# Hybrid gated-linear-attention and HGRN block with norms, projections and residual

A Trainium2 kernel in raw Bass, and a series of changes to it. Each change is traced through the code, then its result is given.

The kernel normalises 512 tokens, projects them through 14 column groups of `w_in`, runs four GLA heads and eight HGRN heads, then projects through four groups of `w_out`, adds the residual and normalises again. Each group of 512 columns arrives in eight pieces: sync loads them into two `raw` slots, scalar makes `w_hi`, vector makes `w_lo`, and tensor accumulates three products per row block into the four `main` banks. Head work is spread as tasks between the pieces, with scores and mean squares in `sc`, outputs in `po`, and key transposes and state updates in `st`. Many buffers are views of `feat`, `val` and `kd` that later stages reuse. Every hand-off rests on counting semaphores such as `lo_ok`, `piece_done`, `free`, `arg_ok` and `mix_lo`, and waits on the same engine's own increments stand where one instruction needs an earlier one finished.

## The inputs

The reference program's inputs, by name, type and shape:

~~~text
x: float32 [1, 512, 2048]
norm_w: float32 [1, 2048]
w_in: float32 [1, 2048, 7184]
gla_w_up: float32 [1, 16, 512]
gla_b_up: float32 [1, 512]
gla_norm_w: float32 [1, 1024]
hgrn_lb_logits: float32 [2, 1024]
hgrn_norm_w: float32 [1, 1024]
w_out: float32 [1, 2048, 2048]
final_norm_w: float32 [2048]
~~~

## The kernel

This version passes the check below.

~~~python
from contextlib import ExitStack
import concourse.bass as bass
from concourse import mybir
ALU = mybir.AluOpType
ACT = mybir.ActivationFunctionType
F32 = mybir.dt.float32
F32R = mybir.dt.float32r
U8 = mybir.dt.uint8
P = 128
T = 512
D = 2048
NT = T // P
KT = D // P
GLA_H, HG_H = 4, 8
LOWRANK = 16
TAU = 16.0
EPS = 1e-6
SCALE = float(P) ** -0.5
GW = 512
PK = 2
NP = KT // PK
RAW, SPL = 2, 4
LEAD = 3
C_GQ, C_GK, C_GV, C_GG = 0, 512, 1024, 2048
C_LR = 3072
C_HQ, C_HF, C_HI, C_HG = 3088, 4112, 5136, 6160
G_V, G_A, G_C, G_D, G_E, G_F, G_END = 0, 2, 4, 8, 10, 14, 18
HP = NP // 2
LNEXP = "natural_log_exp_and_others"
LV = [4, 8, 16, 32, 64]
NL = 1 + len(LV)
NEXP = 3 + len(LV) + 1
NARG = 3 + len(LV)
R_LOG, R_BUP, R_GNW, R_HNW, R_END = 0, 16, 20, 28, 36
T_HQ, T_HF, T_GA = 8, 16, 20
LN_SHIFT = 2
G_MIN = -50.0
LB_MIN = 2.0 ** -60
EXL = [None, 2, 3, 0, 1, 3]
LN2 = 0.6931471805599453
class Steps:
    def __init__(self, eng, sem, i=0, per=0):
        self.eng, self.sem, self.i, self.per, self.n = eng, sem, i, per, 0
    def __call__(self, ins):
        self.n += 1
        ins.then_inc(self.sem, 1)
        self.eng.wait_ge(self.sem, self.i * self.per + self.n)
        return ins
    def check(self):
        assert self.n == self.per, (self.sem, self.n)
def hymba_kernel(nc, x, norm_w, w_in, gla_w_up, gla_b_up, gla_norm_w, lb_logits, hgrn_norm_w, w_out,
                 final_norm_w, out):
    with ExitStack() as ctx:
        def sb(name, shape, dt=F32):
            return ctx.enter_context(nc.sbuf_tensor(name, shape, dt))
        def ps(name):
            return ctx.enter_context(nc.psum_tensor(name, [P, 512], F32))
        def sem(name):
            return ctx.enter_context(nc.semaphore(name))
        h_hi = sb("h_hi", [P, KT, T], F32R)
        h_lo = sb("h_lo", [P, KT, T], F32R)
        raw = sb("raw", [P, RAW, PK, GW])
        w_hi = sb("w_hi", [P, SPL, PK, GW], F32R)
        w_lo = sb("w_lo", [P, SPL, PK, GW], F32R)
        feat = sb("feat", [P, 24, T])
        val = sb("val", [P, NT, 1024])
        reset = sb("reset", [P, T], U8)
        bcum = sb("bcum", [P, T])
        gdec = sb("gdec", [P, T])
        ex = [sb(f"ex{i}", [P, T]) for i in range(4)]
        kl = [sb(f"kl{i}", [P, T]) for i in range(2)]
        ql = [sb("ql0", [P, T]), sb("ql1", [P, T // 2])]
        kd = sb("kd", [P, 3 * P])
        kdT = sb("kdT", [P, 3 * P])
        qe = [sb(f"qe{i}", [P, 3 * P]) for i in range(2)]
        att = sb("att", [P, T])
        state = sb("state", [P, 3 * P])
        vst = [sb(f"vst{i}", [P, NT, P]) for i in range(2)]
        sq = sb("sq", [P, T])
        mask0 = sb("mask0", [P, P], U8)
        lrw = sb("lrw", [P, KT, 2 * LOWRANK], F32R)
        maskl = [sb(f"mask{s}", [P, T // 2], U8) for s in LV]
        ones = sb("ones", [P, P])
        ident = sb("ident", [P, P])
        par = sb("par", [P, R_END])
        lb = sb("lb", [P, HG_H])
        oml = sb("oml", [P, HG_H])
        noml = sb("noml", [P, HG_H])
        cst = sb("cst", [P, 4])
        lbt = sb("lbt", [P, 2 * HG_H])
        dec = sb("dec", [P, 2])
        rsum = sb("rsum", [P, NT])
        rs = sb("rs", [P, 4 * NT])
        main = [ps(f"main{c}") for c in range(4)]
        sc = [ps("sc0"), ps("sc1")]
        po = ps("po")
        st = ps("st")
        side = [sc[0], sc[1], po, st]
        xin = feat[:, 0:16, :].rearrange("p (t a) n -> p t (a n)", t=NT)
        nwb = feat[:, 16:20, :].rearrange("p a n -> p (a n)")
        nrow = val[0:1, 0:2, :].rearrange("p a n -> p (a n)")
        mid = kd[:, 0:P]
        junk = feat[:, 20:24, :].rearrange("p a n -> p (a n)")
        lr_raw = bcum[:, 0:KT * LOWRANK].rearrange("p (k r) -> p k r", k=KT)
        lr = ex[0]
        wup = ex[1]
        prow = ex[3]
        y = [val[:, 0:2, :].rearrange("p a n -> p (a n)"), val[:, 2:4, :].rearrange("p a n -> p (a n)"),
             feat[:, 16:20, :].rearrange("p a n -> p (a n)"), feat[:, 20:24, :].rearrange("p a n -> p (a n)")]
        fnb = feat[:, 0:4, :].rearrange("p a n -> p (a n)")
        fjunk = feat[:, 4:5, :].rearrange("p a n -> p (a n)")
        x_in = [sem(f"x_in{t}") for t in range(NT)]
        nw_in = sem("nw_in")
        par_in = sem("par_in")
        lr_in = sem("lr_in")
        up_in = sem("up_in")
        raw_in = [sem(f"raw_in{s}") for s in range(RAW)]
        x2_in = sem("x2_in")
        fn_in = sem("fn_in")
        out_done = sem("out_done")
        consts = sem("consts")
        cst_ok = sem("cst_ok")
        a_step, v_step, p_step = sem("a_step"), sem("v_step"), sem("p_step")
        lb_arg, z_ok, k_ok, y_fn, ysum, yrt = (sem(n) for n in ("lb_arg", "z_ok", "k_ok", "y_fn", "ysum", "yrt"))
        mid_ok, ln_ok, s_step, norm_ok = sem("mid_ok"), sem("ln_ok"), sem("s_step"), sem("norm_ok")
        sc_seen = sem("sc_seen")
        xss = sem("xss")
        xn_ok = sem("xn_ok")
        xt_ps, xt_hi, xt_lo = sem("xt_ps"), sem("xt_hi"), sem("xt_lo")
        par_ps, par_ok = sem("par_ps"), sem("par_ok")
        lb_e = sem("lb_e")
        lrw_hi, lrw_ok, lr_ps, lr_ok, z_ps, z_abs = (sem(n) for n in ("lrw_hi", "lrw_ok", "lr_ps", "lr_ok", "z_ps", "z_abs"))
        hi_ok, lo_ok, piece_done = sem("hi_ok"), sem("lo_ok"), sem("piece_done")
        full = sem("full")
        free = [sem(f"free{c}") for c in range(4)]
        g_ok = sem("g_ok")
        gate_ok = sem("gate_ok")
        nb_ps, nb_ok, y_sq = sem("nb_ps"), sem("nb_ok"), sem("y_sq")
        arg_ok, exp_ok, kd_ok = sem("arg_ok"), sem("exp_ok"), sem("kd_ok")
        kT_ps, kT_ok, v_ok = sem("kT_ps"), sem("kT_ok"), sem("v_ok")
        lvl_ok, sc_ps, sc_ok = sem("lvl_ok"), sem("sc_ps"), sem("sc_ok")
        u_ps, s_ok, o_ps, sq_ok, ms_ps, rstd_ok = (sem(n) for n in ("u_ps", "s_ok", "o_ps", "sq_ok", "ms_ps", "rstd_ok"))
        mix_hi, mix_lo = sem("mix_hi"), sem("mix_lo")
        yss, yn = sem("yss"), sem("yn")
        def wait_bank(eng, G, c):
            if c < 3:
                eng.wait_ge(full, G * 3 + (c + 1))
            else:
                eng.wait_ge(piece_done, G * NP + NP)
        block = ctx.enter_context(nc.Block())
        @block.sync
        def _(sp):
            def group(src, col, G, pieces=range(NP)):
                for p in pieces:
                    n = NP * G + p
                    s = p % RAW
                    if not (isinstance(n, int) and n < RAW):
                        sp.wait_ge(lo_ok, n - RAW + 1)
                    rows = src[p * PK * P:(p + 1) * PK * P, bass.ds(col, GW)]
                    sp.dma_start(raw[:, s, :, :], rows.rearrange("(k p) n -> p k n", p=P)).then_inc(raw_in[s], 16)
            sp.dma_start(nrow, norm_w.rearrange("(o n) -> o n", o=1)).then_inc(nw_in, 16)
            group(w_in, C_GV, G_V)
            group(w_in, C_GV + GW, G_V + 1)
            with sp.Fori(0, 2) as i:
                group(w_in, i * GW + C_GQ, i + G_A)
            with sp.Fori(0, 2) as i:
                group(w_in, i * GW + C_HQ, i * 2 + G_C)
                group(w_in, i * GW + C_HF, i * 2 + (G_C + 1))
            with sp.Fori(0, 2) as i:
                group(w_in, i * GW + C_HI, i + G_D)
            with sp.Fori(0, 2) as i:
                group(w_in, i * GW + C_GG, i + G_E)
            with sp.Fori(0, 2) as i:
                group(w_in, i * GW + C_HG, i + (G_E + 2))
            group(w_out, 0, G_F, range(LEAD + 1))
            sp.wait_ge(mix_lo, KT)
            for t in range(NT):
                group(w_out, 0, G_F, [LEAD + 1 + t])
                sp.dma_start(y[t], x[t * P:(t + 1) * P, :]).then_inc(x2_in, 16)
            sp.dma_start(fnb, final_norm_w.partition_broadcast(P)).then_inc(fn_in, 16)
            with sp.Fori(0, 3) as i:
                group(w_out, i * GW + GW, i + (G_F + 1))
            for t in range(NT):
                sp.wait_ge(yn, t + 1)
                sp.dma_start(out[t * P:(t + 1) * P, D // 2:], y[t][:, D // 2:]).then_inc(out_done, 16)
            sp.wait_ge(out_done, 2 * 16 * NT)
        @block.gpsimd
        def _(pool):
            n = [0]
            def step(ins):
                n[0] += 1
                ins.then_inc(p_step, 1)
                pool.wait_ge(p_step, n[0])
            step(pool.memset(ones[:, :], 1.0))
            step(pool.memset(ident[:, :], 0.0))
            step(pool.affine_select(out=ident[:, :], in_=ident[:, :], compare_op=ALU.not_equal, fill=1.0, base=0,
                                    pattern=[[-1, P]], channel_multiplier=1))
            pool.sem_inc(consts, 1)
            step(pool.memset(reset[:, :], 1.0))
            step(pool.memset(reset[:, :].rearrange("p (c n) -> p c n", c=NT)[:, :, 0:1], 0.0))
            m = gdec[:, 0:P]
            step(pool.memset(m[:, :], 1.0))
            step(pool.affine_select(out=m[:, :], in_=m[:, :], compare_op=ALU.is_ge, fill=0.0, base=0,
                                    pattern=[[-4, P // 4], [0, 4]], channel_multiplier=1))
            step(pool.affine_select(out=m[:, :], in_=m[:, :], compare_op=ALU.is_ge, fill=0.0, base=0,
                                    pattern=[[4, P // 4], [1, 4]], channel_multiplier=-1))
            step(pool.tensor_copy(mask0[:, :], m[:, :]))
            for s, mk in zip(LV, maskl):
                m = gdec[:, 0:T // 2]
                step(pool.memset(m, 1.0))
                step(pool.affine_select(out=m, in_=m, compare_op=ALU.is_ge, fill=0.0, base=0,
                                        pattern=[[0, NT], [-2 * s, P // (2 * s)], [0, s]], channel_multiplier=1))
                step(pool.affine_select(out=m, in_=m, compare_op=ALU.is_ge, fill=0.0, base=s - 1,
                                        pattern=[[0, NT], [2 * s, P // (2 * s)], [0, s]], channel_multiplier=-1))
                step(pool.tensor_copy(mk[:, :], m))
            step(pool.memset(att[:, :], 0.0))
            step(pool.memset(kl[1][:, :], 0.0))
            pool.sem_inc(consts, 1)
        @block.tensor
        def _(pe):
            def products(p, c, tokens_stationary):
                s = p % SPL
                cs = slice(c * P, (c + 1) * P)
                for kk in range(PK):
                    k = p * PK + kk
                    if tokens_stationary:
                        pairs = [(h_hi[:, k, cs], w_hi[:, s, kk, :]), (h_hi[:, k, cs], w_lo[:, s, kk, :]),
                                 (h_lo[:, k, cs], w_hi[:, s, kk, :])]
                    else:
                        pairs = [(w_hi[:, s, kk, cs], h_hi[:, k, :]), (w_hi[:, s, kk, cs], h_lo[:, k, :]),
                                 (w_lo[:, s, kk, cs], h_hi[:, k, :])]
                    for j, (a, b) in enumerate(pairs):
                        mm = pe.matmul(main[c][:, :], a, b, start=(k == 0 and j == 0), stop=(k == KT - 1 and j == 2))
                if c == 3:
                    mm.then_inc(piece_done, 1)
                elif p == NP - 1:
                    mm.then_inc(full, 1)
            def group(G, tokens_stationary, tasks=None, pieces=range(NP), before=lambda p: None):
                tasks = tasks or {}
                for p in pieces:
                    before(p)
                    pe.wait_ge(lo_ok, G * NP + (p + 1))
                    for c in range(4):
                        if p == 0:
                            pe.wait_ge(free[c], G * 1)
                        products(p, c, tokens_stationary)
                        for f in tasks.get(4 * p + c, ()):
                            f()
            def by_tile(G, pieces, between=lambda p, c: None):
                for c in range(4):
                    for p in pieces:
                        if c == 0:
                            pe.wait_ge(lo_ok, G * NP + (p + 1))
                        products(p, c, True)
                        between(p, c)
            def head_tasks(H, X, nx, at):
                def transposes():
                    pe.wait_ge(kd_ok, H + 1)
                    for c in range(3):
                        mm = pe.transpose(st[:, c * P:(c + 1) * P], kd[:, c * P:(c + 1) * P], ident[:, :])
                    mm.then_inc(kT_ps, 1)
                def level(l):
                    def f():
                        pe.wait_ge(lvl_ok, H * NL + (l + 1))
                        if l >= 2:
                            pe.wait_ge(sc_ok, H * NL + (l - 1))
                        elif l == 0 and nx == 1:
                            pe.wait_ge(rstd_ok, H * 1)
                        w = P if l == 0 else P // 2
                        m = P // 2 if l == NL - 1 else P
                        for c in range(NT):
                            mm = pe.matmul(sc[l % 2][0:m, c * w:(c + 1) * w], kl[l % 2][:, c * P:c * P + m],
                                           ql[l % 2][:, c * w:(c + 1) * w], start=True, stop=True)
                        mm.then_inc(sc_ps, 1)
                    return f
                def update(xx):
                    def f():
                        if xx == 0:
                            pe.wait_ge(kT_ok, H + 1)
                        pe.wait_ge(v_ok, X + (xx + 1))
                        for c in range(3):
                            mm = pe.matmul(st[:, c * P:(c + 1) * P], kdT[:, c * P:(c + 1) * P], vst[vs(xx)][:, c, :],
                                           start=True, stop=True)
                        mm.then_inc(u_ps, 1)
                    return f
                def outputs(xx):
                    def f():
                        pe.wait_ge(sc_ok, H * NL + NL)
                        pe.wait_ge(s_ok, X + (xx + 1))
                        for c in range(NT):
                            cs = slice(c * P, (c + 1) * P)
                            mm = pe.matmul(po[:, cs], vst[vs(xx)][:, c, :], att[:, cs], start=True, stop=(c == 0))
                            if c:
                                mm = pe.matmul(po[:, cs], state[:, (c - 1) * P:c * P], qe[at["slot"]][:, (c - 1) * P:c * P],
                                               start=False, stop=True)
                        mm.then_inc(o_ps, 1)
                    return f
                def meansq(xx):
                    def f():
                        pe.wait_ge(sq_ok, X + (xx + 1))
                        mm = pe.matmul(sc[0][:, :], ones[:, :], sq[:, :], start=(xx == 0), stop=(xx == nx - 1))
                        if xx == nx - 1:
                            mm.then_inc(ms_ps, 1)
                    return f
                def vs(xx):
                    return xx if nx == 2 else at["slot"]
                todo = {}
                todo.setdefault(at["T"], []).append(transposes)
                for l in range(NL):
                    todo.setdefault(at["L"][l], []).append(level(l))
                for xx in range(nx):
                    todo.setdefault(at["U"][xx], []).append(update(xx))
                    todo.setdefault(at["O"][xx], []).append(outputs(xx))
                    todo.setdefault(at["M"][xx], []).append(meansq(xx))
                return todo
            pe.wait_ge(consts, 1)
            pe.wait_ge(nw_in, 16)
            for j in range(4):
                pe.matmul(main[j][:, :], ones[0:1, :], nrow[:, j * 512:(j + 1) * 512], start=True,
                          stop=True).then_inc(nb_ps, 1)
            def transposes(t):
                pe.wait_ge(xn_ok, t + 1)
                for j in range(4):
                    if t:
                        pe.wait_ge(xt_lo, 4 * (t - 1) + j + 1)
                    for k in range(4 * j, 4 * j + 4):
                        mm = pe.transpose(side[j][:, (k % 4) * P:(k % 4 + 1) * P], xin[:, t, k * P:(k + 1) * P], ident[:, :])
                    mm.then_inc(xt_ps, 1)
            def between(p, c):
                if p == 1 and c < 3:
                    transposes(c + 1)
                if p == HP - 1 and c < 3:
                    pe.wait_ge(xt_lo, 4 * (c + 2))
            def low_rank():
                pe.wait_ge(lrw_ok, 1)
                for k in range(KT):
                    pe.matmul(st[0:2 * LOWRANK, :], lrw[:, k, :], h_hi[:, k, :], start=(k == 0), stop=False)
                    mm = pe.matmul(st[0:2 * LOWRANK, :], lrw[:, k, :], h_lo[:, k, :], start=False, stop=(k == KT - 1))
                mm.then_inc(lr_ps, 1)
            def parameters():
                pe.wait_ge(par_in, 64)
                pe.transpose(po[:, 0:R_END], prow[0:R_END, 0:P], ident[0:R_END, 0:R_END]).then_inc(par_ps, 1)
            def decay_inputs():
                pe.wait_ge(lr_ok, 1)
                pe.wait_ge(up_in, 32)
                for h, bank in enumerate(side):
                    mm = pe.matmul(bank[:, :], wup[0:2 * LOWRANK, h * P:(h + 1) * P], lr[0:2 * LOWRANK, :],
                                   start=True, stop=True)
                    mm.then_inc(z_ps, 1)
            pe.wait_ge(nb_ok, 4)
            transposes(0)
            pe.wait_ge(xt_lo, 4)
            by_tile(0, range(HP), between)
            group(0, True, {31: [parameters]}, range(HP, NP))
            group(1, True, {8: [low_rank], 16: [decay_inputs]})
            with pe.Fori(0, 2) as i:
                group(i + G_A, False)
            gla_at = dict(slot=0, T=7, L=[9, 11, 12, 14, 15, 17], U=[13, 22], O=[19, 24], M=[21, 26])
            with pe.Fori(0, 2) as i:
                for a in range(2):
                    H = i * 2 + a
                    group(i * 2 + (G_C + a), False, head_tasks(H, H * 2, 2, gla_at))
            def hg_at(u):
                z = 16 * u
                return dict(slot=u, T=z, L=[z + q for q in (1, 2, 4, 6, 8, 9)], U=[z + 3], O=[z + 10], M=[z + 12])
            def hg_pair(m):
                return head_tasks(m + GLA_H, m + 8, 1, hg_at(0)) | head_tasks(m + (GLA_H + 1), m + 9, 1, hg_at(1))
            group(G_D, True)
            group(G_D + 1, True, hg_pair(0))
            with pe.Fori(0, 2) as i:
                group(i + G_E, False, hg_pair(i * 2 + 2))
            group(G_E + 2, False, hg_pair(6))
            group(G_E + 3, False)
            group(G_F, True, before=lambda p: pe.wait_ge(mix_lo, PK * (p + 1)))
            with pe.Fori(0, 2) as i:
                group(i + (G_F + 1), True)
            group(G_F + 3, True, pieces=range(HP))
            by_tile(G_F + 3, range(HP, NP))
        @block.scalar
        def _(act):
            step = Steps(act, a_step)
            def split(G, p):
                q = p + LEAD
                if isinstance(G, int) and G * NP + q >= G_END * NP:
                    return
                act.wait_ge(raw_in[q % RAW], G * (NP // RAW * 16) + 16 * (q // RAW + 1))
                if not (isinstance(G, int) and G * NP + q < SPL):
                    act.wait_ge(piece_done, G * NP + (q - SPL + 1))
                act.activation(w_hi[:, q % SPL, :, :], raw[:, q % RAW, :, :], ACT.Copy).then_inc(hi_ok, 1)
            def group(G, tasks, take, first=0):
                for p in range(NP):
                    if p >= first:
                        split(G, p)
                    for f in tasks.get(p, ()):
                        f()
                for c in range(4):
                    wait_bank(act, G, c)
                    take(c)
            def head(H, X, nx, slot, q_tile):
                def e(n_arg, dst, src, scale=1.0):
                    act.wait_ge(arg_ok, H * NARG + n_arg)
                    act.activation(dst, src, ACT.Exp, scale=scale).then_inc(exp_ok, 1)
                def decay():
                    m = X - 8
                    r = feat[:, m + T_HF, :]
                    act.activation(gdec[:, :], r, ACT.Ln, bias=lb[:, bass.ds(m, 1)],
                                   scale=oml[:, bass.ds(m, 1)]).then_inc(g_ok, 1)
                    act.activation(r, r, ACT.Identity, bias=oml[:, bass.ds(m, 1)],
                                   scale=noml[:, bass.ds(m, 1)]).then_inc(k_ok, 1)
                def early():
                    e(2, ex[2][:, 0:3 * P], ex[2][:, 0:3 * P])
                    e(2, ex[3][:, 0:3 * P], bcum[:, P:T])
                    e(3, ex[1][:, :], ex[0][:, :], -1.0)
                    e(3, ex[0][:, :], ex[0][:, :])
                def values():
                    for xx in range(nx):
                        col = (X + xx) * P if nx == 2 else (X - 8) * P
                        act.activation(vst[xx if nx == 2 else slot][:, :, :], val[:, :, bass.ds(col, P)],
                                       ACT.Copy).then_inc(v_ok, 1)
                def level(l):
                    def f():
                        e(3 + l, ex[EXL[l]][:, :], ex[EXL[l]][:, :])
                    return f
                def keys():
                    act.wait_ge(kT_ps, H + 1)
                    act.activation(kdT[:, :], st[:, 0:3 * P], ACT.Copy).then_inc(kT_ok, 1)
                def take(xx):
                    def f():
                        act.wait_ge(o_ps, X + (xx + 1))
                        act.activation(feat[:, q_tile + xx, :], po[:, :], ACT.Copy)
                        act.activation(sq[:, :], po[:, :], ACT.Square).then_inc(sq_ok, 1)
                    return f
                def rstd():
                    act.wait_ge(ms_ps, H + 1)
                    act.activation(sq[:, :], sc[0][:, :], ACT.Ln, bias=cst[:, 0:1],
                                   scale=2.0 ** -LN_SHIFT / (P * nx)).then_inc(ln_ok, 1)
                    act.wait_ge(ln_ok, H + 1)
                    act.activation(sq[:, :], sq[:, :], ACT.Exp, bias=cst[:, 1:2], scale=-0.5).then_inc(rstd_ok, 1)
                return dict(decay=decay, early=early, values=values, level=level, keys=keys, take=take, rstd=rstd)
            for t in range(NT):
                act.dma_start(xin[:, t, :], x[t * P:(t + 1) * P, :]).then_inc(x_in[t], 16)
            act.dma_start(prow[R_LOG:R_BUP, 0:P], lb_logits).then_inc(par_in, 16)
            act.dma_start(prow[R_BUP:R_GNW, 0:P], gla_b_up).then_inc(par_in, 16)
            act.dma_start(prow[R_GNW:R_HNW, 0:P], gla_norm_w).then_inc(par_in, 16)
            act.dma_start(prow[R_HNW:R_END, 0:P], hgrn_norm_w).then_inc(par_in, 16)
            act.dma_start(lr_raw, w_in[:, C_LR:C_LR + LOWRANK].rearrange("(k p) r -> p k r", p=P)).then_inc(lr_in, 16)
            for a in range(2):
                act.dma_start(wup[a * LOWRANK:(a + 1) * LOWRANK, :], gla_w_up).then_inc(up_in, 16)
            for j in range(4):
                act.wait_ge(nb_ps, j + 1)
                act.activation(nwb[:, j * 512:(j + 1) * 512], main[j][:, :], ACT.Copy).then_inc(nb_ok, 1)
            act.wait_ge(cst_ok, 1)
            def squares(t):
                act.wait_ge(x_in[t], 16)
                step(act.activation(junk, xin[:, t, :], ACT.Square, accum_out=rs[:, t:t + 1]))
                step(act.activation(rs[:, t:t + 1], rs[:, t:t + 1], ACT.Sqrt, bias=cst[:, 2:3], scale=1.0 / D))
                act.sem_inc(xss, 1)
            def highs(t):
                for j in range(4):
                    act.wait_ge(xt_ps, 4 * t + j + 1)
                    act.activation(h_hi[:, 4 * j:4 * j + 4, t * P:(t + 1) * P],
                                   side[j][:, :].rearrange("p (a n) -> p a n", a=4), ACT.Copy).then_inc(xt_hi, 1)
            squares(0)
            split(0, -3)
            split(0, -2)
            highs(0)
            squares(1)
            split(0, -1)
            split(0, 0)
            highs(1)
            squares(2)
            highs(2)
            squares(3)
            highs(3)
            act.wait_ge(lr_in, 16)
            step(act.activation(lrw[:, :, 0:LOWRANK], lr_raw, ACT.Copy))
            act.sem_inc(lrw_hi, 1)
            act.preload_act_table_set(LNEXP)
            def bounds():
                act.wait_ge(lb_arg, 1)
                step(act.activation(lbt[:, :], lbt[:, :], ACT.Exp))
                act.sem_inc(lb_e, 1)
            def low_rank():
                act.wait_ge(lr_ps, 1)
                act.activation(lr[0:2 * LOWRANK, :], st[0:2 * LOWRANK, :], ACT.Copy).then_inc(lr_ok, 1)
            def decays():
                for h, bank in enumerate(side):
                    act.wait_ge(z_ps, h + 1)
                    if h >= 2:
                        act.wait_ge(z_ok, h - 1)
                    t = ex[2 + h % 2][:, :]
                    step(act.activation(t, bank[:, :], ACT.Abs, bias=par[:, R_BUP + h:R_BUP + h + 1]))
                    step(act.activation(t, t, ACT.Exp, scale=-1.0))
                    step(act.activation(t, t, ACT.Ln, bias=cst[:, 3:4]))
                    act.sem_inc(z_abs, 1)
            def store(tile, scale=1.0, func=ACT.Copy):
                def f(c):
                    act.activation(feat[:, tile(c), :], main[c][:, :], func, scale=scale).then_inc(free[c], 1)
                return f
            group(0, {}, lambda c: None, 1)
            group(1, {0: [bounds], 3: [low_rank], 5: [decays]}, lambda c: None)
            group(G_A, {}, store(lambda c: 2 * c, SCALE))
            group(G_A + 1, {}, store(lambda c: 2 * c + 1))
            def gla_steps(H):
                h = head(H, H * 2, 2, 0, H * 2)
                lv = h["level"]
                return {0: [h["early"], h["values"]], 1: [lv(1), h["keys"], lv(2)], 2: [lv(3), lv(4), lv(5)],
                        4: [h["take"](0)], 5: [h["take"](1)], 6: [h["rstd"]]}
            with act.Fori(0, 2) as i:
                group(i * 2 + G_C, gla_steps(i * 2), store(lambda c: i * 4 + (T_HQ + c), SCALE))
                group(i * 2 + (G_C + 1), gla_steps(i * 2 + 1),
                      store(lambda c: i * 4 + (T_HF + c), 1.0, ACT.Sigmoid))
                act.preload_act_table_set(LNEXP)
            def hg_head(m, u):
                return head(m + (GLA_H + u), m + (8 + u), 1, u % 2, m + (8 + u))
            def hg_pair(m, more=True):
                hs = [hg_head(m, u) for u in range(3 if more else 2)]
                todo = {}
                for u in range(2):
                    h, nxt, lv, z = hs[u], hs[u + 1:u + 2], hs[u]["level"], 4 * u
                    todo[z] = [lv(1), h["values"], h["keys"], lv(2)]
                    todo[z + 1] = [lv(3), lv(4)]
                    todo[z + 2] = [lv(5)] + [f for x in nxt for f in (x["decay"], x["early"])] + [h["take"](0)]
                    todo[z + 3] = [h["rstd"]]
                return todo
            def silu(c):
                act.activation(main[c][:, :], main[c][:, :], ACT.Silu).then_inc(gate_ok, 1)
            h0 = hg_head(0, 0)
            group(G_D, {4: [h0["decay"], h0["early"]]}, lambda c: None)
            for c in range(4):
                act.wait_ge(free[c], G_D + 1)
            group(G_D + 1, hg_pair(0), lambda c: None)
            for c in range(4):
                act.wait_ge(free[c], G_D + 2)
            with act.Fori(0, 2) as i:
                group(i + G_E, hg_pair(i * 2 + 2), silu)
                act.preload_act_table_set(LNEXP)
            group(G_E + 2, hg_pair(6, False), silu)
            def mixed(*ks):
                def f():
                    for k in ks:
                        act.wait_ge(free[k % 4], G_E + k // 4 + 1)
                        act.activation(h_hi[:, k, :], feat[:, k, :], ACT.Copy).then_inc(mix_hi, 1)
                return f
            group(G_E + 3, {p: [mixed(2 * p - 2, 2 * p - 1)] for p in range(1, 7)}, silu)
            mixed(*range(12, KT))()
            def out_squares(i, stp):
                def f(c):
                    act.wait_ge(free[c], i + (G_F + 1))
                    stp(act.activation(fjunk, y[c][:, bass.ds(i * GW, GW)], ACT.Square,
                                       accum_out=rs[:, bass.ds(i + 4 * c, 1)]))
                return f
            with act.Fori(0, 3) as i:
                stp = Steps(act, y_sq, i, 4)
                group(i + G_F, {}, out_squares(i, stp))
            for p in range(NP):
                split(G_F + 3, p)
            for c in range(NT):
                act.wait_ge(free[c], G_END)
                step(act.activation(fjunk, y[c][:, 3 * GW:], ACT.Square, accum_out=rs[:, 4 * c + 3:4 * c + 4]))
                act.sem_inc(yss, 1)
                act.wait_ge(ysum, c + 1)
                step(act.activation(rsum[:, c:c + 1], rsum[:, c:c + 1], ACT.Sqrt, bias=cst[:, 2:3], scale=1.0 / D))
                act.sem_inc(yrt, 1)
                act.wait_ge(y_fn, c + 1)
                step(act.activation(y[c][:, 0:D // 2], y[c][:, 0:D // 2], ACT.Copy, scale=rsum[:, c:c + 1]))
                act.dma_start(out[c * P:(c + 1) * P, 0:D // 2], y[c][:, 0:D // 2]).then_inc(out_done, 16)
        @block.vector
        def _(dve):
            step = Steps(dve, v_step)
            def split(G, p):
                q = p + LEAD
                if isinstance(G, int) and G * NP + q >= G_END * NP:
                    return
                dve.wait_ge(hi_ok, G * NP + (q + 1))
                dve.tensor_tensor(w_lo[:, q % SPL, :, :], raw[:, q % RAW, :, :], w_hi[:, q % SPL, :, :],
                                  ALU.subtract).then_inc(lo_ok, 1)
            def group(G, tasks, take, first=0):
                for p in range(NP):
                    if p >= first:
                        split(G, p)
                    for f in tasks.get(p, ()):
                        f()
                for c in range(4):
                    wait_bank(dve, G, c)
                    take(c)
            def head(H, X, nx, slot, q_tile, k_tile, g_tile):
                q, k = feat[:, q_tile, :], feat[:, k_tile, :]
                def halves(ap, s):
                    v = ap.rearrange("p (b two s) -> p b two s", two=2, s=s)
                    return v[:, :, 0, :], v[:, :, 1, :]
                def arg(l):
                    s = LV[l - 1]
                    bk, bq = halves(bcum[:, :], s)
                    ek, eq = halves(ex[EXL[l]][:, :], s)
                    ref = bk[:, :, s - 1:s].to_broadcast([P, T // (2 * s), s])
                    if l == 1:
                        dve.wait_ge(kd_ok, H + 1)
                    else:
                        dve.wait_ge(lvl_ok, H * NL + (3 if l == 5 else 1))
                    dve.tensor_tensor(ek, ref, bk, ALU.subtract)
                    dve.tensor_tensor(eq, bq, ref, ALU.subtract).then_inc(arg_ok, 1)
                def scale(l):
                    s = LV[l - 1]
                    dve.wait_ge(exp_ok, H * NEXP + (4 + l))
                    kh, _ = halves(k, s)
                    _, qh = halves(q, s)
                    ek, eq = halves(ex[EXL[l]][:, :], s)
                    keys, _ = halves(kl[l % 2][:, :], s)
                    dve.tensor_tensor(keys, kh, ek, ALU.mult)
                    dve.tensor_tensor(ql[l % 2][:, 0:T // 2].rearrange("p (b s) -> p b s", s=s), qh, eq,
                                      ALU.mult).then_inc(lvl_ok, 1)
                def scores(l):
                    if l:
                        dve.wait_ge(sc_ok, H * NL + l)
                    dve.wait_ge(sc_ps, H * NL + (l + 1))
                    dve.sem_inc(sc_seen, 1)
                    if l == 0:
                        dve.copy_predicated(
                            att[:, :].rearrange("p (c n) -> p c n", c=NT),
                            mask0[:, :].rearrange("p (o n) -> p o n", o=1).to_broadcast([P, NT, P]),
                            sc[0][:, :].rearrange("p (c n) -> p c n", c=NT)).then_inc(sc_ok, 1)
                    elif l < NL - 1:
                        s = LV[l - 1]
                        _, a = halves(att[:, :], s)
                        dve.copy_predicated(a, maskl[l - 1][:, :].rearrange("p (b s) -> p b s", s=s),
                                            sc[l % 2][:, 0:T // 2].rearrange("p (b s) -> p b s", s=s)).then_inc(sc_ok, 1)
                    else:
                        s = P // 2
                        _, a = halves(att[0:s, :], s)
                        dve.tensor_copy(a, sc[l % 2][0:s, 0:T // 2].rearrange("p (b s) -> p b s", s=s)).then_inc(sc_ok, 1)
                def args():
                    if nx == 1:
                        dve.wait_ge(g_ok, X - 7)
                    dve.tensor_tensor_scan(bcum[:, :], reset[:, :], gdec[:, :] if nx == 1 else feat[:, g_tile, :],
                                           0.0, ALU.mult, ALU.add).then_inc(arg_ok, 1)
                def ends():
                    dve.wait_ge(arg_ok, H * NARG + 1)
                    bc = bcum[:, :].rearrange("p (c n) -> p c n", c=NT)[:, 0:3, :]
                    dve.tensor_tensor(ex[2][:, 0:3 * P].rearrange("p (c n) -> p c n", c=3),
                                      bc[:, :, P - 1:P].to_broadcast([P, 3, P]), bc, ALU.subtract).then_inc(arg_ok, 1)
                    b4 = bcum[:, :].rearrange("p (b r) -> p b r", r=4)
                    dve.tensor_tensor(mid, b4[:, :, 1], b4[:, :, 2], ALU.add).then_inc(mid_ok, 1)
                    dve.wait_ge(mid_ok, H + 1)
                    dve.scalar_tensor_tensor(out=ex[0][:, :].rearrange("p (b r) -> p b r", r=4),
                                             in0=mid.rearrange("p (b o) -> p b o", o=1).to_broadcast([P, P, 4]),
                                             scalar=-0.5, in1=b4, op0=ALU.mult, op1=ALU.add).then_inc(arg_ok, 1)
                def early():
                    if nx == 1:
                        dve.wait_ge(k_ok, X - 7)
                    dve.wait_ge(exp_ok, H * NEXP + 1)
                    dve.wait_ge(arg_ok, H * NARG + 3)
                    dve.tensor_tensor(kd[:, :], k[:, 0:3 * P], ex[2][:, 0:3 * P], ALU.mult).then_inc(kd_ok, 1)
                    arg(1)
                    dve.wait_ge(exp_ok, H * NEXP + 2)
                    dve.tensor_tensor(qe[slot][:, :], q[:, P:T], ex[3][:, 0:3 * P], ALU.mult)
                    dve.tensor_copy(dec[:, :], ex[3][:, 0:2 * P].rearrange("p (c n) -> p c n", c=2)[:, :, P - 1])
                    dve.wait_ge(exp_ok, H * NEXP + 3)
                    dve.tensor_tensor(kl[0][:, :], k, ex[1][:, :], ALU.mult)
                    dve.wait_ge(exp_ok, H * NEXP + 4)
                    dve.tensor_tensor(ql[0][:, :], q, ex[0][:, :], ALU.mult).then_inc(lvl_ok, 1)
                    arg(2)
                def states(xx):
                    def f():
                        dve.wait_ge(u_ps, X + (xx + 1))
                        dve.tensor_copy(state[:, 0:P], st[:, 0:P]).then_inc(s_step, 1)
                        for c in (1, 2):
                            dve.wait_ge(s_step, (X + xx) * 2 + c)
                            dve.scalar_tensor_tensor(out=state[:, c * P:(c + 1) * P], in0=state[:, (c - 1) * P:c * P],
                                                     scalar=dec[:, c - 1:c], in1=st[:, c * P:(c + 1) * P],
                                                     op0=ALU.mult, op1=ALU.add).then_inc(s_step if c == 1 else s_ok, 1)
                    return f
                def norm():
                    dve.wait_ge(rstd_ok, H + 1)
                    for xx in range(nx):
                        o = feat[:, q_tile + xx, :]
                        dve.scalar_tensor_tensor(out=o, in0=o, scalar=par[:, bass.ds(X + (R_GNW + xx), 1)],
                                                 in1=sq[:, :], op0=ALU.mult, op1=ALU.mult).then_inc(norm_ok, 1)
                def on(f, *ls):
                    return [lambda l=l: f(l) for l in ls]
                return dict(args=args, ends=ends, early=early, norm=norm, states=states, arg=lambda l: on(arg, l)[0],
                            scale=lambda l: on(scale, l)[0], scores=lambda l: on(scores, l)[0])
            for j, v in enumerate((EPS * 2.0 ** -LN_SHIFT, -0.5 * LN_SHIFT * LN2, EPS, 1.0)):
                step(dve.memset(cst[:, j:j + 1], v))
            dve.sem_inc(cst_ok, 1)
            def normalise(t):
                dve.wait_ge(xss, t + 1)
                step(dve.reciprocal(rs[:, t:t + 1], rs[:, t:t + 1]))
                step(dve.scalar_tensor_tensor(out=xin[:, t, :], in0=xin[:, t, :], scalar=rs[:, t:t + 1], in1=nwb,
                                              op0=ALU.mult, op1=ALU.mult))
                dve.sem_inc(xn_ok, 1)
            def lows(t):
                for j in range(4):
                    dve.wait_ge(xt_hi, 4 * t + j + 1)
                    h = (slice(None), slice(4 * j, 4 * j + 4), slice(t * P, (t + 1) * P))
                    dve.tensor_tensor(h_lo[h], side[j][:, :].rearrange("p (a n) -> p a n", a=4), h_hi[h],
                                      ALU.subtract).then_inc(xt_lo, 1)
            dve.wait_ge(nb_ok, 4)
            normalise(0)
            split(0, -3)
            split(0, -2)
            lows(0)
            normalise(1)
            split(0, -1)
            split(0, 0)
            lows(1)
            normalise(2)
            lows(2)
            normalise(3)
            lows(3)
            dve.wait_ge(lrw_hi, 1)
            step(dve.tensor_tensor(lrw[:, :, LOWRANK:], lr_raw, lrw[:, :, 0:LOWRANK], ALU.subtract))
            dve.sem_inc(lrw_ok, 1)
            def values(half):
                def f(c):
                    dve.tensor_copy(val[:, c, bass.ds(half * GW, GW)], main[c][:, :]).then_inc(free[c], 1)
                return f
            group(0, {}, values(0), 1)
            dve.wait_ge(par_ps, 1)
            step(dve.tensor_copy(par[:, :], po[:, 0:R_END]))
            l0, l1 = par[:, 0:HG_H], par[:, HG_H:2 * HG_H]
            step(dve.tensor_tensor(lb[:, :], l0, l1, ALU.max))
            step(dve.tensor_tensor(lbt[:, 0:HG_H], l0, lb[:, :], ALU.subtract))
            step(dve.tensor_tensor(lbt[:, HG_H:2 * HG_H], l1, lb[:, :], ALU.subtract))
            dve.sem_inc(lb_arg, 1)
            dve.wait_ge(lb_e, 1)
            step(dve.tensor_tensor(oml[:, :], lbt[:, 0:HG_H], lbt[:, HG_H:2 * HG_H], ALU.add))
            step(dve.reciprocal(oml[:, :], oml[:, :]))
            step(dve.tensor_tensor(lb[:, :], lbt[:, 0:HG_H], oml[:, :], ALU.mult))
            step(dve.tensor_scalar(oml[:, :], lb[:, :], -1.0, 1.0, ALU.mult, ALU.add))
            step(dve.tensor_scalar(noml[:, :], lb[:, :], 1.0, -1.0, ALU.mult, ALU.add))
            step(dve.tensor_scalar(lb[:, :], lb[:, :], LB_MIN, None, ALU.max))
            dve.wait_ge(consts, 2)
            def decays():
                for h, bank in enumerate(side):
                    dve.wait_ge(z_abs, h + 1)
                    step(dve.tensor_scalar(gdec[:, :], bank[:, :], par[:, R_BUP + h:R_BUP + h + 1], 0.0, ALU.add, ALU.min))
                    g = feat[:, T_GA + h, :]
                    step(dve.tensor_tensor(g, gdec[:, :], ex[2 + h % 2][:, :], ALU.subtract))
                    dve.sem_inc(z_ok, 1)
                    step(dve.tensor_scalar(g, g, 1.0 / TAU, G_MIN, ALU.mult, ALU.max))
            group(1, {5: [decays]}, values(1))
            group(G_A, {}, lambda c: None)
            group(G_A + 1, {}, lambda c: None)
            def gla_steps(H):
                h = head(H, H * 2, 2, 0, H * 2, H * 2 + 1, H + T_GA)
                ar, sl, cp = h["arg"], h["scale"], h["scores"]
                return {0: [h["args"], h["ends"], h["early"]], 1: [sl(1), ar(3), cp(0), sl(2), ar(4)],
                        2: [cp(1), sl(3), ar(5), cp(2), sl(4), h["states"](0), cp(3), sl(5)],
                        3: [cp(4), cp(5)], 5: [h["states"](1)], 6: [h["norm"]]}
            with dve.Fori(0, 2) as i:
                group(i * 2 + G_C, gla_steps(i * 2), lambda c: None)
                group(i * 2 + (G_C + 1), gla_steps(i * 2 + 1), lambda c: None)
            def hg_head(m, u):
                return head(m + (GLA_H + u), m + (8 + u), 1, u % 2, m + (T_HQ + u), m + (T_HF + u), None)
            def hg_pair(m, more=True):
                hs = [hg_head(m, u) for u in range(3 if more else 2)]
                todo = {}
                for u in range(2):
                    h, nxt, z = hs[u], hs[u + 1:u + 2], 4 * u
                    ar, sl, cp = h["arg"], h["scale"], h["scores"]
                    todo[z] = [sl(1), ar(3), cp(0), sl(2), ar(4)]
                    todo[z + 1] = [cp(1), sl(3), ar(5), cp(2), h["states"](0), sl(4)]
                    todo[z + 2] = ([cp(3), sl(5), cp(4)] + [x["args"] for x in nxt] + [cp(5)]
                                   + [f for x in nxt for f in (x["ends"], x["early"])])
                    todo[z + 3] = [h["norm"]]
                return todo
            def gates(e):
                def f(c):
                    dve.wait_ge(gate_ok, e * 4 + (c + 1))
                    dve.wait_ge(norm_ok, e * 4 + (c + 1))
                    o = feat[:, e * 4 + c, :]
                    dve.tensor_tensor(o, o, main[c][:, :], ALU.mult).then_inc(free[c], 1)
                return f
            h0 = hg_head(0, 0)
            group(G_D, {4: [h0["args"], h0["ends"], h0["early"]]}, values(0))
            group(G_D + 1, hg_pair(0), values(1))
            with dve.Fori(0, 2) as i:
                group(i + G_E, hg_pair(i * 2 + 2), gates(i))
            group(G_E + 2, hg_pair(6, False), gates(2))
            def mixed(*ks):
                def f():
                    for k in ks:
                        dve.wait_ge(mix_hi, k + 1)
                        dve.tensor_tensor(h_lo[:, k, :], feat[:, k, :], h_hi[:, k, :], ALU.subtract).then_inc(mix_lo, 1)
                return f
            group(G_E + 3, {p: [mixed(2 * p - 2, 2 * p - 1)] for p in range(1, 7)}, gates(3))
            mixed(*range(12, KT))()
            def residual(i):
                def f(c):
                    dve.wait_ge(x2_in, 16 * NT)
                    o = y[c][:, bass.ds(i * GW, GW)]
                    dve.tensor_tensor(o, o, main[c][:, :], ALU.add).then_inc(free[c], 1)
                return f
            with dve.Fori(0, 3) as i:
                group(i + G_F, {}, residual(i))
            def weigh(c):
                def f():
                    dve.wait_ge(fn_in, 16)
                    dve.wait_ge(y_sq, 12)
                    step(dve.tensor_tensor(y[c][:, 0:3 * GW], y[c][:, 0:3 * GW], fnb[:, 0:3 * GW], ALU.mult))
                return f
            for p in range(NP):
                split(G_F + 3, p)
                if 1 <= p <= NT:
                    weigh(p - 1)()
            for c in range(NT):
                wait_bank(dve, G_F + 3, c)
                residual(3)(c)
                dve.wait_ge(yss, c + 1)
                step(dve.tensor_reduce(rsum[:, c:c + 1], rs[:, 4 * c:4 * c + 4], mybir.AxisListType.X, ALU.add))
                dve.sem_inc(ysum, 1)
                step(dve.tensor_tensor(y[c][:, 3 * GW:], y[c][:, 3 * GW:], fnb[:, 3 * GW:], ALU.mult))
                dve.wait_ge(yrt, c + 1)
                step(dve.reciprocal(rsum[:, c:c + 1], rsum[:, c:c + 1]))
                dve.sem_inc(y_fn, 1)
                dve.tensor_scalar(y[c][:, D // 2:], y[c][:, D // 2:], rsum[:, c:c + 1], None, ALU.mult).then_inc(yn, 1)
def kernel(x, norm_w, w_in, gla_w_up, gla_b_up, gla_norm_w, hgrn_lb_logits, hgrn_norm_w, w_out, final_norm_w):
    import numpy as np
    import concourse.bacc as bacc
    from concourse.bass_utils import run_bass_kernel_spmd
    given = {
        "x": np.asarray(x).reshape(T, D), "norm_w": np.asarray(norm_w).reshape(D),
        "w_in": np.asarray(w_in)[0], "gla_w_up": np.asarray(gla_w_up)[0],
        "gla_b_up": np.asarray(gla_b_up).reshape(GLA_H, P), "gla_norm_w": np.asarray(gla_norm_w).reshape(8, P),
        "lb_logits": np.asarray(hgrn_lb_logits).reshape(2 * HG_H, P),
        "hgrn_norm_w": np.asarray(hgrn_norm_w).reshape(HG_H, P), "w_out": np.asarray(w_out)[0],
        "final_norm_w": np.asarray(final_norm_w),
    }
    nc = bacc.Bacc("TRN2", target_bir_lowering=False, num_devices=1)
    arrays, args = {}, {}
    for name, a in given.items():
        a = np.ascontiguousarray(a)
        arrays[f"in_{name}"] = a
        args[name] = nc.dram_tensor(f"in_{name}", a.shape, mybir.dt.from_np(a.dtype), kind="ExternalInput").ap()
    args["out"] = nc.dram_tensor("out_y", (T, D), F32, kind="ExternalOutput").ap()
    hymba_kernel(nc, **args)
    r = run_bass_kernel_spmd(nc, [arrays], core_ids=[0])
    return r.results[0]["out_y"].reshape(1, T, D)
~~~

## The check

Each version is built for the chip and then run in the instruction-level simulator with its race detector on. The run must end, and the outputs must be finite and agree with the reference within bounds. A version can fail by a data race (a PSUM bank conflict among them), a semaphore race, a deadlock, NaN or inf, wrong values, a read of memory that it has not written, or a refusal by the build. The simulator fills memory that was never written with NaN and refuses most reads of bytes that still belong to an earlier tile.

## Change 1, to the kernel above

~~~diff
--- before.py
+++ after.py
@@ -100,6 +100,8 @@
         nwb = feat[:, 16:20, :].rearrange("p a n -> p (a n)")
         nrow = val[0:1, 0:2, :].rearrange("p a n -> p (a n)")
         mid = kd[:, 0:P]
+        ones = kd[:, 0:P]
+        sq_hi = lrw.rearrange("p k r -> p (k r)")
         junk = feat[:, 20:24, :].rearrange("p a n -> p (a n)")
         lr_raw = bcum[:, 0:KT * LOWRANK].rearrange("p (k r) -> p k r", k=KT)
         lr = ex[0]
@@ -119,7 +121,7 @@
         fn_in = sem("fn_in")
         out_done = sem("out_done")
         consts = sem("consts")
-        cst_ok = sem("cst_ok")
+        cst_ok, ones_ok, onesr_ok = sem("cst_ok"), sem("ones_ok"), sem("onesr_ok")
         a_step, v_step, p_step = sem("a_step"), sem("v_step"), sem("p_step")
         lb_arg, z_ok, k_ok, y_fn, ysum, yrt = (sem(n) for n in ("lb_arg", "z_ok", "k_ok", "y_fn", "ysum", "yrt"))
         mid_ok, ln_ok, s_step, norm_ok = sem("mid_ok"), sem("ln_ok"), sem("s_step"), sem("norm_ok")
@@ -127,19 +129,22 @@
         xss = sem("xss")
         xn_ok = sem("xn_ok")
         xt_ps, xt_hi, xt_lo = sem("xt_ps"), sem("xt_hi"), sem("xt_lo")
-        par_ps, par_ok = sem("par_ps"), sem("par_ok")
+        par_ps = sem("par_ps")
         lb_e = sem("lb_e")
-        lrw_hi, lrw_ok, lr_ps, lr_ok, z_ps, z_abs = (sem(n) for n in ("lrw_hi", "lrw_ok", "lr_ps", "lr_ok", "z_ps", "z_abs"))
+        lrw_hi, lrw_ok, lr_ps, lr_ok = sem("lrw_hi"), sem("lrw_ok"), sem("lr_ps"), sem("lr_ok")
+        z_ps, z_abs = sem("z_ps"), sem("z_abs")
         hi_ok, lo_ok, piece_done = sem("hi_ok"), sem("lo_ok"), sem("piece_done")
         full = sem("full")
         free = [sem(f"free{c}") for c in range(4)]
         g_ok = sem("g_ok")
         gate_ok = sem("gate_ok")
-        nb_ps, nb_ok, y_sq = sem("nb_ps"), sem("nb_ok"), sem("y_sq")
+        nb_ps, nb_ok, nb_ok_act, y_sq = sem("nb_ps"), sem("nb_ok"), sem("nb_ok_act"), sem("y_sq")
         arg_ok, exp_ok, kd_ok = sem("arg_ok"), sem("exp_ok"), sem("kd_ok")
         kT_ps, kT_ok, v_ok = sem("kT_ps"), sem("kT_ok"), sem("v_ok")
         lvl_ok, sc_ps, sc_ok = sem("lvl_ok"), sem("sc_ps"), sem("sc_ok")
-        u_ps, s_ok, o_ps, sq_ok, ms_ps, rstd_ok = (sem(n) for n in ("u_ps", "s_ok", "o_ps", "sq_ok", "ms_ps", "rstd_ok"))
+        u_ps, s_ok, o_ps = sem("u_ps"), sem("s_ok"), sem("o_ps")
+        sq_ok, ms_ps, rstd_ok = sem("sq_ok"), sem("ms_ps"), sem("rstd_ok")
+        sq_cut, o_ok = sem("sq_cut"), sem("o_ok")
         mix_hi, mix_lo = sem("mix_hi"), sem("mix_lo")
         yss, yn = sem("yss"), sem("yn")
         def wait_bank(eng, G, c):
~~~

The change rebinds `ones` to `kd[:, 0:P]`, adds a view `sq_hi` of `lrw`, drops `par_ok`, and declares several semaphores that nothing uses yet. Two things are to be checked: whether `ones` still holds 1.0 at every `meansq` matmul although `early` and `ends` write `kd` and `mid`, and whether `lrw.rearrange` and the changed set of semaphores are accepted by the build.

`pool.memset(ones[:, :], 1.0)` now fills `kd[:, 0:P]`, and the four norm-weight matmuls read 1.0 there behind `pe.wait_ge(consts, 1)`. No line writes 1.0 there again. In head 0 `ends` writes `mid`, the same 128 columns, and `early` then writes all 384 columns of `kd` with keys times `ex[2]`.

The tensor engine passes `pe.wait_ge(kd_ok, H + 1)` at task 7, and `meansq` follows at tasks 21 and 26, so its stationary operand is the decayed keys. GLA keys are stored from the projection with `ACT.Copy` and carry both signs. `sc[0]` therefore receives signed weighted sums of `sq` instead of sums of squares. `rstd` applies `ACT.Ln` to `sc[0]` with a positive scale and a bias of `EPS / 4`; a negative argument has no real logarithm, so NaN appears there.

`lrw.rearrange("p k r -> p (k r)")` merges two adjacent free dims into a view that no instruction uses. `par_ok` occurs only in its declaration, and 79 semaphores are declared against the 256 on the core (the Trainium skill, "Trainium Architecture — The Big Picture"), of which some are reserved. The build accepts this; the run fails at head 0's `rstd`.

Verdict: it produces NaN or inf.

Result: the version produced NaN or inf.

~~~text
NonfiniteError: dt.float32@sc0_set:[[512, 128], [1, 512]]_acted has 33152 nan elements, 50.5859375%
~~~

## Change 2, to the kernel above

~~~diff
--- before.py
+++ after.py
@@ -536,14 +536,10 @@
                 group(i + G_E, hg_pair(i * 2 + 2), silu)
                 act.preload_act_table_set(LNEXP)
             group(G_E + 2, hg_pair(6, False), silu)
-            def mixed(*ks):
-                def f():
-                    for k in ks:
-                        act.wait_ge(free[k % 4], G_E + k // 4 + 1)
-                        act.activation(h_hi[:, k, :], feat[:, k, :], ACT.Copy).then_inc(mix_hi, 1)
-                return f
-            group(G_E + 3, {p: [mixed(2 * p - 2, 2 * p - 1)] for p in range(1, 7)}, silu)
-            mixed(*range(12, KT))()
+            group(G_E + 3, {}, silu)
+            for k in range(KT):
+                act.wait_ge(free[k % 4], G_E + k // 4 + 1)
+                act.activation(h_hi[:, k, :], feat[:, k, :], ACT.Copy).then_inc(mix_hi, 1)
             def out_squares(i, stp):
                 def f(c):
                     act.wait_ge(free[c], i + (G_F + 1))
@@ -611,8 +607,6 @@
                     dve.tensor_tensor(ql[l % 2][:, 0:T // 2].rearrange("p (b s) -> p b s", s=s), qh, eq,
                                       ALU.mult).then_inc(lvl_ok, 1)
                 def scores(l):
-                    if l:
-                        dve.wait_ge(sc_ok, H * NL + l)
                     dve.wait_ge(sc_ps, H * NL + (l + 1))
                     dve.sem_inc(sc_seen, 1)
                     if l == 0:
~~~

The change moves the scalar engine's `h_hi` copies behind all of `group(G_E + 3, ...)`, leaves the vector engine's `mixed` tasks inside that group, and drops the `sc_ok` wait in `scores`. Two things are to be checked: whether successive writes of `att` in `scores` stay ordered without that wait, and whether every `mix_hi` wait in vector's `mixed` can be met before `lo_ok` must advance.

`scores(0)` writes all 512 columns of `att`, and `scores(1)` writes the second four of every eight, so the second output pattern lies inside the first. Between them in `gla_steps` stand `sl(2)` and `ar(4)`. The first waits for an `exp_ok` that rests on `arg(2)` in `early`, the second for `lvl_ok` at `H * NL + 1`; both lie ahead of `cp(0)`, and the `hi_ok` of the split at `p = 2` rests on nothing from `cp(0)` either. `scores(1)` waits only for `sc_ps` at `H * NL + 2`, from tensor `level(1)`, which waits for the `lvl_ok` of `sl(1)`. Only `l >= 2` gives `level` an `sc_ok` wait. The chain reaches back to `sl(1)`, and nothing covers the completion of `scores(0)`: the two `att` writes race.

A second fault lies in group 13. Vector's split at `p = 1` brings `lo_ok` to 109, then `mixed(0, 1)` waits for `mix_hi` 1. Scalar copies only after its whole group, yet at `p = 4` it needs piece 111. Sync holds that load for `lo_ok` 110, which is vector's split at `p = 2`. The circle is a deadlock, but head 0 sits in group 4, so the race is met first.

Verdict: it fails with a data race.

Result: the version failed with a data race.

~~~text
RaceCondition: Single-core race (core 0)
WRITE(att) without proper synchronization with prior op WRITE(att) which is DVE instruction #114, but this WRITE is only synchronized with DVE instructions through #111.
Prior Instruction I-5865 : DVE CopyPredicated out=[dt.float32@att_set:[[512, 128], [1, 512]]] in=[dt.uint8@mask0_set:[[128, 128], [0, 4], [1, 128]], dt.float32@sc0_set:[[512, 128], [1, 512]]]  update:S[sc_ok]++1
Current Instruction I-5888 : DVE CopyPredicated out=[dt.float32@att_set+4:[[512, 128], [8, 64], [1, 4]]] in=[dt.uint8@mask4_set:[[256, 128], [1, 256]], dt.float32@sc1_set:[[512, 128], [1, 256]]]  update:S[sc_ok]++1
~~~

## Change 3, to the kernel above

~~~diff
--- before.py
+++ after.py
@@ -649,7 +649,6 @@
                     if nx == 1:
                         dve.wait_ge(k_ok, X - 7)
                     dve.wait_ge(exp_ok, H * NEXP + 1)
-                    dve.wait_ge(arg_ok, H * NARG + 3)
                     dve.tensor_tensor(kd[:, :], k[:, 0:3 * P], ex[2][:, 0:3 * P], ALU.mult).then_inc(kd_ok, 1)
                     arg(1)
                     dve.wait_ge(exp_ok, H * NEXP + 2)
~~~

The change removes from the vector engine's `early` the wait for the third `arg_ok` increment, which stands before the write of `kd`. Two things are to be checked: whether the `scalar_tensor_tensor` in `ends` has finished reading `mid` before `early` overwrites `kd`, and whether `arg_ok` reaches `H * NARG + 3` only once `ex[0]` is complete for the scalar engine's `e(3, ...)`.

`mid` is `kd[:, 0:P]`. In `ends` the vector engine adds into `mid`, waits for `mid_ok`, and issues a `scalar_tensor_tensor` that reads `mid` and makes the head's third `arg_ok` increment; the first is the scan in `args`, the second the `ex[2]` subtraction. `early` next writes all 384 columns of `kd`. The wait left for GLA heads is `exp_ok` at `H * NEXP + 1`, and HGRN heads add `k_ok`. That first `exp_ok` comes from scalar's `e(2, ex[2]...)`, which waits for `arg_ok` at `H * NARG + 2`. The chain thus proves the subtraction finished and says nothing of the `scalar_tensor_tensor`. The write of `kd` is unordered against the read of `mid` in its first 128 columns: a data race, first met at head 0.

Scalar's `e(3, ...)` counts on the third increment coming from the `ex[0]` instruction. The fourth comes from `arg(1)`, which waits for `kd_ok`, and that is raised by a vector compute instruction issued after the `scalar_tensor_tensor`. Without the deleted line `arg(1)` still stands behind the third. So nothing is lost here, and the check breaks at the `kd` write.

Verdict: it fails with a data race.

Result: the version failed with a data race.

~~~text
RaceCondition: Single-core race (core 0)
WRITE(kd) without proper synchronization with prior op READ(kd) which is DVE instruction #99, but this WRITE is only synchronized with DVE instructions through #98.
Prior Instruction I-5790 : DVE TensorScalarPtr wait:S[mid_ok]>=R[DVE_tmp_5787] out=[dt.float32@ex0_set:[[512, 128], [1, 512]]] in=[dt.float32@kd_set:[[384, 128], [1, 128], [0, 4]], -0.5, dt.float32@bcum_set:[[512, 128], [1, 512]]] op0=AluOpType.mult reverse0=False op1=AluOpType.add reverse1=False apply_transpose=False is_tensor_scalar_addr=False is_scalar_tensor_tensor=True is_tensor_tensor_scan=False negate_second_output=False  update:S[arg_ok]++1
[cut]
~~~

## Change 4, to the kernel above

~~~diff
--- before.py
+++ after.py
@@ -175,9 +175,9 @@
             group(w_out, 0, G_F, range(LEAD + 1))
             sp.wait_ge(mix_lo, KT)
             for t in range(NT):
-                group(w_out, 0, G_F, [LEAD + 1 + t])
                 sp.dma_start(y[t], x[t * P:(t + 1) * P, :]).then_inc(x2_in, 16)
             sp.dma_start(fnb, final_norm_w.partition_broadcast(P)).then_inc(fn_in, 16)
+            group(w_out, 0, G_F, range(LEAD + 1, NP))
             with sp.Fori(0, 3) as i:
                 group(w_out, i * GW + GW, i + (G_F + 1))
             for t in range(NT):
@@ -536,14 +536,10 @@
                 group(i + G_E, hg_pair(i * 2 + 2), silu)
                 act.preload_act_table_set(LNEXP)
             group(G_E + 2, hg_pair(6, False), silu)
-            def mixed(*ks):
-                def f():
-                    for k in ks:
-                        act.wait_ge(free[k % 4], G_E + k // 4 + 1)
-                        act.activation(h_hi[:, k, :], feat[:, k, :], ACT.Copy).then_inc(mix_hi, 1)
-                return f
-            group(G_E + 3, {p: [mixed(2 * p - 2, 2 * p - 1)] for p in range(1, 7)}, silu)
-            mixed(*range(12, KT))()
+            group(G_E + 3, {}, silu)
+            for k in range(KT):
+                act.wait_ge(free[k % 4], G_E + k // 4 + 1)
+                act.activation(h_hi[:, k, :], feat[:, k, :], ACT.Copy).then_inc(mix_hi, 1)
             def out_squares(i, stp):
                 def f(c):
                     act.wait_ge(free[c], i + (G_F + 1))
@@ -778,14 +774,10 @@
             with dve.Fori(0, 2) as i:
                 group(i + G_E, hg_pair(i * 2 + 2), gates(i))
             group(G_E + 2, hg_pair(6, False), gates(2))
-            def mixed(*ks):
-                def f():
-                    for k in ks:
-                        dve.wait_ge(mix_hi, k + 1)
-                        dve.tensor_tensor(h_lo[:, k, :], feat[:, k, :], h_hi[:, k, :], ALU.subtract).then_inc(mix_lo, 1)
-                return f
-            group(G_E + 3, {p: [mixed(2 * p - 2, 2 * p - 1)] for p in range(1, 7)}, gates(3))
-            mixed(*range(12, KT))()
+            group(G_E + 3, {}, gates(3))
+            for k in range(KT):
+                dve.wait_ge(mix_hi, k + 1)
+                dve.tensor_tensor(h_lo[:, k, :], feat[:, k, :], h_hi[:, k, :], ALU.subtract).then_inc(mix_lo, 1)
             def residual(i):
                 def f(c):
                     dve.wait_ge(x2_in, 16 * NT)
~~~

The change puts the last four `G_F` weight pieces behind the `y` and `fnb` loads, and moves both engines' `mixed` work behind `group(G_E + 3, ...)`. Two things are to be checked: whether `mix_lo` can reach `KT` with only the first `LEAD + 1` pieces of `G_F` issued, and whether `h_hi` and `h_lo` are overwritten only after the tensor engine's last `G_E + 3` read.

Sync issues pieces 112 to 115 of `G_F` = 14 and then stands at `sp.wait_ge(mix_lo, KT)`. In group 13 `split` takes `q = p + LEAD`, so the eight splits handle pieces 107 to 114 and bring `lo_ok` to 115. Tensor needs only 112 to end that group. The scalar copies then wait for `free[k % 4]` up to 14; each group adds one per bank, and `gates(3)` makes the fourteenth without awaiting a copy. Vector's loop waits only for `mix_hi`, so `mix_lo` reaches 16. Piece 116 then waits for `lo_ok` 115, already there, and pieces 117 to 119 follow vector's splits in group 14, which precede `residual` and its `x2_in` wait.

Both engines leave group 13 through `wait_bank` with `c` = 3, which is `piece_done` at 112. That increment sits on the group's last matmul, bank 3 of piece 7. The Trainium skill ("PSUM — Partial Sum Buffer") states that matmuls start and complete in program order, so every read of `h_hi` and `h_lo` in group 13 is over before a copy starts. Tensor enters piece `p` of `G_F` behind `mix_lo` at `PK * (p + 1)`, with both halves written.

Verdict: it passes the check.

Result: the version passed the check.

## Change 5, on top of change 4

~~~diff
--- before.py
+++ after.py
@@ -175,9 +175,9 @@
             group(w_out, 0, G_F, range(LEAD + 1))
             sp.wait_ge(mix_lo, KT)
             for t in range(NT):
+                group(w_out, 0, G_F, [LEAD + 1 + t])
                 sp.dma_start(y[t], x[t * P:(t + 1) * P, :]).then_inc(x2_in, 16)
             sp.dma_start(fnb, final_norm_w.partition_broadcast(P)).then_inc(fn_in, 16)
-            group(w_out, 0, G_F, range(LEAD + 1, NP))
             with sp.Fori(0, 3) as i:
                 group(w_out, i * GW + GW, i + (G_F + 1))
             for t in range(NT):
~~~

The change issues one `G_F` weight piece before each `y[t]` load again, instead of all four after the `fnb` load. Two things are to be checked: whether each piece's `lo_ok` wait can be met without any `y` or `fnb` load queued behind it, and whether the `y[t]` and `fnb` loads still follow the last reads of `val` and `feat`.

Behind `sp.wait_ge(mix_lo, KT)` sync now alternates pieces 116 to 119 with `y[0]` to `y[3]`; these pieces wait for `lo_ok` 115, 116, 117 and 118. Group 13's last split handled piece 114, so 115 stands already. The other three counts come from vector's splits of pieces 115, 116 and 117, at `p` = 0 to 2 of group 14. Scalar's matching splits wait for `piece_done` 112, 113 and 114. Tensor gets there with `lo_ok` 113 and 114, `mix_lo` 2 and 4, and `free[c]` 14 from `gates(3)`. `x2_in` is first awaited in `residual`, after all eight splits, and `fn_in` in `weigh`, so no load queued behind a piece is needed for it.

The wait for `mix_lo` 16 still precedes every `y` and `fnb` load. Sixteen vector subtractions have then read `feat` tiles 0 to 15, each behind the `mix_hi` of scalar's read. `val` is last read for `X` = 15: `v_ok` 16 leads through tensor's `u_ps` 16 to vector's `states`, ahead of those subtractions. Tiles 16 to 23 are last read by `scale(5)`, whose `lvl_ok` leads through `sc_ps` to `scores(5)`. All targets are free.

Verdict: it passes the check.

Result: the version passed the check.

## Change 6, on top of change 4

~~~diff
--- before.py
+++ after.py
@@ -536,10 +536,14 @@
                 group(i + G_E, hg_pair(i * 2 + 2), silu)
                 act.preload_act_table_set(LNEXP)
             group(G_E + 2, hg_pair(6, False), silu)
-            group(G_E + 3, {}, silu)
-            for k in range(KT):
-                act.wait_ge(free[k % 4], G_E + k // 4 + 1)
-                act.activation(h_hi[:, k, :], feat[:, k, :], ACT.Copy).then_inc(mix_hi, 1)
+            def mixed(*ks):
+                def f():
+                    for k in ks:
+                        act.wait_ge(free[k % 4], G_E + k // 4 + 1)
+                        act.activation(h_hi[:, k, :], feat[:, k, :], ACT.Copy).then_inc(mix_hi, 1)
+                return f
+            group(G_E + 3, {p: [mixed(2 * p - 2, 2 * p - 1)] for p in range(1, 7)}, silu)
+            mixed(*range(12, KT))()
             def out_squares(i, stp):
                 def f(c):
                     act.wait_ge(free[c], i + (G_F + 1))
~~~

The change spreads the scalar engine's `h_hi` copies over the pieces of `group(G_E + 3, ...)` again, while the vector engine's `h_lo` subtractions stay behind its group. Two things are to be checked: whether each `h_hi[:, k, :]` is overwritten only after the tensor engine's last `G_E + 3` read of it, and whether the `free` waits in `mixed` are met without vector work that itself awaits `mixed`.

Scalar's `split(G, p)` in group 13 waits for `piece_done` at `G * NP + (q - SPL + 1)`, which with `q = p + 3` is 104 + `p`. `mixed(2 * p - 2, 2 * p - 1)` follows it at `p` = 1 to 6, and those two row blocks are the ones `products` reads in piece `p - 1`. `piece_done` is raised by bank 3, the last bank of a piece, and the Trainium skill ("PSUM — Partial Sum Buffer") states that matmuls complete in program order. All four banks have therefore read the blocks before they are overwritten. Blocks 12 to 15 come after `wait_bank` on `piece_done` 112. `h_lo` is untouched until vector has passed the same count.

Copies 0 to 11 wait for `free[k % 4]` at 11, 12 and 13, made by `gates(0)` to `gates(2)`; vector runs these before group 13, on `gate_ok` from scalar's earlier groups and `norm_ok` from its own `norm` steps, which await scalar's `rstd_ok`. Copies 12 to 15 need 14 from `gates(3)`, whose `gate_ok` comes from the `silu` calls scalar makes before them. Vector's `mix_hi` waits stand behind its whole group 13, so its splits keep feeding `lo_ok` and no wait closes a circle.

Verdict: it passes the check.

Result: the version passed the check.
